# A change to a kernel

A Trainium2 kernel in Tile. Each change is traced through the code before it is run; then its result is given, and at the end why.

## The inputs

From the reference program:

~~~python
D_MODEL = 1024
BATCH = 1
SEQ = 1024
DEPTH = 1
DEC_BATCH = 8
DEC_SEQ = 1
PAST_LEN = 8192
PAGE_SIZE = 128
MIX_WIDTH = D_MODEL
POOL_WIDTH = MIX_WIDTH // 2
POOL_WINDOWS = (2, 4, 8, 16)
POOL_GROUPS = len(POOL_WINDOWS)
POOL_GROUP_WIDTH = POOL_WIDTH // POOL_GROUPS
POOL_BUF = max(POOL_WINDOWS) - 1
GLA_WIDTH = MIX_WIDTH - POOL_WIDTH
GLA_HEADS = 4
GLA_DV = GLA_WIDTH // GLA_HEADS
GLA_DK = GLA_DV // 2
GLA_KEY_WIDTH = GLA_HEADS * GLA_DK
GLA_GATE_RANK = 16
GLA_GATE_NORM = 16.0
GLA_CHUNK = 64
MEM_TOKENS = 256
MEM_HEADS = 4
MEM_HEAD_DIM = D_MODEL // MEM_HEADS
D_FF = 4 * D_MODEL
EPS = 1e-6
SPLITS = (POOL_WIDTH, POOL_WIDTH + GLA_KEY_WIDTH, POOL_WIDTH + 2 * GLA_KEY_WIDTH,
          POOL_WIDTH + 2 * GLA_KEY_WIDTH + GLA_WIDTH, POOL_WIDTH + 2 * GLA_KEY_WIDTH + 2 * GLA_WIDTH)
IN_COLS = POOL_WIDTH + 2 * GLA_KEY_WIDTH + 2 * GLA_WIDTH + GLA_GATE_RANK
kernel_name = 'hybrid_pool_gla_memxattn_step'
~~~

The reference program's inputs, by name, type and shape:

~~~text
x_prompt: float32 [1, 1024, 1024]
x_sample: float32 [8, 1, 1024]
state_pool: float32 [1, 8, 15, 512]
state_gla: float32 [1, 8, 4, 64, 128]
cache_mem_k: float32 [1, 8, 256, 4, 256]
cache_mem_v: float32 [1, 8, 256, 4, 256]
mem_prompt: float32 [1, 256, 1024]
norm_mix_g: float32 [1, 1024]
w_in: float32 [1, 1024, 2064]
w_forget_up: float32 [1, 16, 256]
b_forget: float32 [1, 256]
w_pool: float32 [1, 4, 128, 128]
pool_scale: float32 [1, 512]
gla_norm_g: float32 [1, 4, 128]
w_out: float32 [1, 1024, 1024]
mem_norm_g: float32 [1, 1024]
w_km: float32 [1, 1024, 1024]
w_vm: float32 [1, 1024, 1024]
norm_mem_g: float32 [1, 1024]
w_qm: float32 [1, 1024, 1024]
w_om: float32 [1, 1024, 1024]
norm_ffn_g: float32 [1, 1024]
w_up: float32 [1, 1024, 4096]
w_down: float32 [1, 4096, 1024]
norm_final_g: float32 [1024]
~~~

## The kernel

This version passes the check below. Parts that the changes do not touch are left out, as marked.

~~~python
from contextlib import ExitStack
import concourse.bass as bass
import concourse.tile as tile
from concourse import mybir
from concourse.masks import make_identity
from concourse._compat import with_exitstack
F32 = mybir.dt.float32
F32R = mybir.dt.float32r
AF = mybir.ActivationFunctionType
ALU = mybir.AluOpType
AX = mybir.AxisListType
PSUM = bass.MemoryType.PSUM
DRAM = bass.MemoryType.DRAM
P = 128
D = 1024
KC = D // P
TP = 1024
NB = 8
NT = TP + NB
NG = 3
GS = NT // NG
POOL_W = (2, 4, 8, 16)
NBUF = 15
GH = 4
DK = 64
DV = 128
NCH = TP // P
MT = 256
MC = MT // P
MH = 4
MD = 256
FF = 4096
FC = 4
FB = FF // (FC * P)
HA = 512
HB = NT - HA
# ... lines 37 to 46 stand in the diff
ATTN = ("g0 ..... V00 N ... k0 g1 ........ q0 g2 .. q1 .. S00 .... T00 g3 . S01 ..... C00 T01 s00 V04 . s02 . s06 "
        "s04 g4 .. k1 q2 C01 .. w0 z0 S10 .... q3 g5 p00 k2 S11 p01 q4 . s12 T10 .. s16 .. C10 s14 . T11 . x0 V10 "
        "s10 . g6 C11 q5 . s20 . w1 s24 .. z1 S20 p10 k3 V14 s26 .... T20 g7 .. S21 .... s22 . T21 . C20 q7 V20 q6 "
        "s32 S30 w2 V24 p11 C21 O0 .. s34 x1 z2 s30 T30 S31 p20 V30 C30 p21 s36 w3 T31 . x2 V34 z3 p30 ... C31 p31 "
        "x3 ..")
@with_exitstack
def body(ctx, tc, a, o):
    nc = tc.nc
    V, A, G, PE, SY = nc.vector, nc.scalar, nc.gpsimd, nc.tensor, nc.sync
    const = ctx.enter_context(tc.tile_pool(name="const", bufs=1))
    S = ctx.enter_context(tc.tile_pool(name="S", bufs=19))
    dr = ctx.enter_context(tc.tile_pool(name="dr", bufs=1, space=DRAM))
    tmp = ctx.enter_context(tc.tile_pool(name="tmp", bufs=4))
    front = ctx.enter_context(ExitStack())
    sm = front.enter_context(tc.tile_pool(name="sm", bufs=2))
    wp = front.enter_context(tc.tile_pool(name="wp", bufs=2))
    front_p = ctx.enter_context(ExitStack())
    mp = front_p.enter_context(tc.tile_pool(name="mp", bufs=2, space=PSUM))
    accp = front_p.enter_context(tc.tile_pool(name="accp", bufs=2, space=PSUM))
    BANKS = NG
    def slot(shape, dt=F32, name="slot"):
        return S.tile(shape, dt, tag="s", name=name)
    def T(name, n=NT):
        return tmp.tile([P, n], F32, tag="t", name=name)
    def f(x):
        return x.bitcast(F32)
    def g3(x):
# ... lines 74 to 87 stand in the diff
            pt = mp.tile([P, 4, P], F32, tag="m", name="ptg")
            PE.transpose(pt[:, 0, :n], grow, ident[:n, :n])
            V.tensor_copy(out=gcol, in_=pt[:, 0, :n])
        return turn
    gains_turn = gains("mem_norm_g")
    mem = slot([P, MC, D], F32, "mem")
    for c in range(MC):
        SY.dma_start(mem[:, c, :], a["mem_prompt"][0, c * P:(c + 1) * P, :])
    ident = const.tile([P, P], F32, name="ident")
    make_identity(nc, ident)
    ones = const.tile([P, P], F32R, name="ones")
    V.memset(f(ones), 1.0)
    expb = const.tile([P, 1], F32, name="expb")
    V.memset(expb, -0.5 * LN_SHIFT * LN2)
    mask = const.tile([P, P], F32, name="mask")
    V.memset(mask, 1.0)
    G.affine_select(out=mask, in_=mask, compare_op=ALU.is_ge, fill=0.0, base=0, pattern=[[1, P]], channel_multiplier=-1)
    icnt = const.tile([P, 16], F32, name="icnt")
    G.iota(icnt, pattern=[[1, 16]], base=1, channel_multiplier=0, allow_small_or_imprecise_dtypes=True)
    V.reciprocal(out=icnt, in_=icnt)
    NR = NB * NBUF
    selw = const.tile([P, 4, NB], F32, name="selw")
    for gi, w in enumerate(POOL_W):
        V.memset(selw[:, gi, :], 1.0 / w)
        G.affine_select(out=selw[:, gi, :], in_=selw[:, gi, :], compare_op=ALU.is_ge, fill=0.0,
                        base=-(16 - w), pattern=[[-NBUF, NB]], channel_multiplier=1)
        G.affine_select(out=selw[:, gi, :], in_=selw[:, gi, :], compare_op=ALU.is_ge, fill=0.0,
                        base=NBUF - 1, pattern=[[NBUF, NB]], channel_multiplier=-1)
    sel2 = const.tile([2 * NB, NB], F32, name="sel2")
    sel2b = const.tile([2 * NB, NB], F32, name="sel2b")
    for t, r in ((sel2, 0), (sel2b, NB)):
        V.memset(t, 1.0)
        G.affine_select(out=t, in_=t, compare_op=ALU.is_equal, fill=0.0, base=-r, pattern=[[-1, NB]],
                        channel_multiplier=1)
    V.tensor_tensor(out=sel2, in0=sel2, in1=sel2b, op=ALU.add)
    gains_turn()
    def split(dst_hi, dst_lo, src, scale=None, eng=None):
        if scale is None:
            A.copy(out=dst_hi, in_=src)
            (eng or V).tensor_tensor(out=dst_lo, in0=src, in1=f(dst_hi), op=ALU.subtract)
        else:
            A.activation(out=dst_hi, in_=src, func=AF.Copy, scale=scale)
            V.scalar_tensor_tensor(out=dst_lo, in0=src, scalar=scale, in1=f(dst_hi), op0=ALU.mult, op1=ALU.subtract)
    def two(t):
        return t[:, 0, :], t[:, 1, :]
    def load_w(src, name):
        n = src.shape[1]
        K = src.shape[0] // P
        sv = src.rearrange("(k p) c -> p k c", p=P)
        out = []
        for k in range(0, K, 4):
            raw = wp.tile([P, 4, n], F32, tag="raw", name=name, bufs=3)
            SY.dma_start(raw, sv[:, k:k + 4, :])
            hi = wp.tile([P, 4, n], F32R, tag="whi", name=name + "h", bufs=3)
            lo = wp.tile([P, 4, n], F32R, tag="wlo", name=name + "l", bufs=3)
            split(hi, lo, raw)
            out += [(hi[:, i, :], lo[:, i, :]) for i in range(4)]
        return out
    ALL = [(g * GS, g * GS + GS) for g in range(NG)]
    HALVES = [[(0, HA)], [(HA, HA + HB // 2), (HA + HB // 2, NT)]]
    def gemm_steps(src, X, name, cols=ALL):
        W = src if isinstance(src, list) else load_w(src, name)
        acc = accp.tile([P, BANKS, 512], F32, tag="acc", name="acc")
        yield acc[:, :len(cols), :cols[0][1] - cols[0][0]]
        for k in range(len(W)):
            hi, lo = W[k]
            for i, (w, j) in enumerate(((hi, 0), (hi, 1), (lo, 0))):
                for g, (c0, c1) in enumerate(cols):
                    PE.matmul(acc[:, g, :c1 - c0], w, X[k][j][:, c0:c1],
                              start=(k == 0 and i == 0), stop=(k == len(W) - 1 and i == 2))
            yield
    def gemm_chunk(src, X, name):
        it = gemm_steps(src, X, name)
        acc = next(it)
        for _ in it:
            pass
        return acc
    going = []
    def begin(src, X, name, n, done, *args, cols=ALL):
        assert not going
        it = gemm_steps(src, X, name, cols)
        going.append((it, next(it), [n], done, args))
    def step():
        it, acc, n, done, args = going[0]
        next(it)
        n[0] -= 1
        if n[0] == 0:
            going.clear()
            done(acc, *args)
    def rsqrt_(out, v, t):
        A.activation(out=t, in_=v, func=AF.Ln, scale=2.0 ** -LN_SHIFT)
        A.activation(out=out, in_=t, func=AF.Exp, scale=-0.5, bias=expb[:out.shape[0]])
        A.activation(out=t, in_=out, func=AF.Square)
        V.tensor_tensor(out=t, in0=t, in1=v, op=ALU.mult)
        A.activation(out=t, in_=t, func=AF.Copy, scale=-0.5, bias=1.5)
        V.tensor_tensor(out=out, in0=out, in1=t, op=ALU.mult)
    tn = sm.tile([P, 3, NCH + 1], F32, tag="tn", name="tn", bufs=1)
    V.memset(tn, 1.0)
    def spread(out, col, n):
        for t0 in range(0, n, 512):
            pt = mp.tile([P, 512], F32, tag="m", name="ptr")
            for t in range(t0, min(t0 + 512, n), P):
                m = min(P, n - t)
                dg = sm.tile([P, P], F32, tag="k05", name="dg")
                V.tensor_scalar(out=dg[:m, :m], in0=ident[:m, :m], scalar1=col[:m, t // P:t // P + 1], scalar2=None,
                                op0=ALU.mult)
                PE.matmul(pt[:, t - t0:t - t0 + m], f(ones)[:m], dg[:m, :m], start=True, stop=True)
            m = min(512, n - t0)
            A.copy(out=out[:, t0:t0 + m], in_=pt[:, :m])
    def tokens_rsqrt():
        V.tensor_scalar(out=tn[:, 1, :], in0=tn[:, 0, :], scalar1=1.0 / D, scalar2=EPS, op0=ALU.mult, op1=ALU.add)
        rsqrt_(tn[:, 0, :], tn[:, 1, :], tn[:, 2, :])
    def tokens_sum(ss, name):
        pt = accp.tile([P, BANKS, 512], F32, tag="acc", name="pts")
        for g in range(NG):
            PE.matmul(pt[:, g, :GS], f(ones), ss[:, g * GS:(g + 1) * GS], start=True, stop=True)
        v, t = T("v"), T("vt")
        r = sm.tile([P, NT], F32, tag="rbc", name=name, bufs=1)
        V.tensor_scalar(out=g3(v), in0=pt[:, :, :GS], scalar1=1.0 / D, scalar2=EPS, op0=ALU.mult, op1=ALU.add)
        rsqrt_(r, v, t)
        rr.append(r)
    def tokens_spread(name):
        r = sm.tile([P, NT], F32, tag="rbc", name=name, bufs=1)
        spread(r, tn[:, 0, :], NT)
        rr.append(r)
    rr = []
    class SumSq:
        def __init__(self):
            self.ss = T("ss")
            self.n = 0
        def add(self, x):
            if self.n == 0:
                A.activation(out=self.ss, in_=x, func=AF.Square)
            else:
                sq = T("sq")
                A.activation(out=sq, in_=x, func=AF.Square)
                eng = V if self.n == KC - 1 else G
                eng.tensor_tensor(out=self.ss, in0=self.ss, in1=sq, op=ALU.add)
            self.n += 1
    w_in = a["w_in"][0]
    UC, QC, KCC, VC, GC = 0, 4, 6, 8, 12
    mkT_d = dr.tile([P, KC, MT], F32, name="mkT_d")
    mv_d = dr.tile([P, MC, D], F32, name="mv_d")
    xd = dr.tile([KC, P, NT], F32, name="xd")
    mn = [slot([P, KC, MT], F32R, "mn%d" % j) for j in range(2)]
    mr = sm.tile([P, 3, MC], F32, tag="mr", name="mr", bufs=1)
    rm = sm.tile([P, MT], F32, tag="k1", name="rm")
    WK, H, FW, xt = {}, [], [], []
    def k_load(c):
        w = WK[c] = slot([P, 2, KC, P], F32R, "wk")
        src = a["w_km"][0][:, c * P:(c + 1) * P].rearrange("(k p) c -> p k c", p=P)
        for i in range(2):
# ... lines 240 to 246 stand in the diff
            SY.dma_start(t, a["x_prompt"][0, i * 2 * P:(i + 1) * 2 * P, :].rearrange("(c p) d -> p c d", p=P))
        else:
            t = slot([NB, D], F32, "xs")
            SY.dma_start(t, a["x_sample"][:, 0, :])
        xt.append(t)
    def x_square(i):
        if i < 4:
            for j in range(2):
                A.activation(out=T("junk", D), in_=xt[i][:, j, :], func=AF.Square,
                             accum_out=tn[:, 0, 2 * i + j:2 * i + j + 1])
        else:
            A.activation(out=T("junk", D)[:NB], in_=xt[i], func=AF.Square, accum_out=tn[:NB, 0, NCH:])
    def mem_square():
        for c in range(MC):
            A.activation(out=T("junk", D), in_=mem[:, c, :], func=AF.Square, accum_out=mr[:, 0, c:c + 1])
        V.tensor_scalar(out=mr[:, 0, :], in0=mr[:, 0, :], scalar1=1.0 / D, scalar2=EPS, op0=ALU.mult, op1=ALU.add)
        rsqrt_(mr[:, 1, :], mr[:, 0, :], mr[:, 2, :])
    def mem_turn(c):
        for k in range(0, KC, 4):
            pt = mp.tile([P, 4, P], F32, tag="m", name="ptm")
            for kk in range(4):
                PE.transpose(pt[:, kk, :], mem[:, c, (k + kk) * P:(k + kk + 1) * P], ident)
            ms = slice(c * P, (c + 1) * P)
            mg = T("mg", 4 * P).rearrange("p (k n) -> p k n", k=4)
            V.tensor_tensor(out=mg, in0=pt, in1=gv["mem_norm_g"][:, k:k + 4].unsqueeze(2).broadcast_to([P, 4, P]),
# ... lines 272 to 278 stand in the diff
                PE.matmul(acc[:, 0, :MT], w[:, x, k, :], mn[y][:, k, :], start=(k == 0 and q == 0),
                          stop=(k == KC - 1 and q == 2))
        WK[c] = acc
    def k_scale(c):
        V.tensor_tensor(out=mkT[:, c, :], in0=WK.pop(c)[:, 0, :MT], in1=rm, op=ALU.mult)
    def k_turn(c):
        pt = mp.tile([P, 2, MT], F32, tag="m", name="ptk")
        for m in range(MC):
            PE.transpose(pt[:, 0, m * P:(m + 1) * P], mkT[:, c, m * P:(m + 1) * P], ident)
        A.copy(out=mk_tok[:, :, c * P:(c + 1) * P], in_=pt[:, 0, :].rearrange("p (m n) -> p m n", m=MC))
    def x_chunk(k):
        xT = T("xT")
        acc = accp.tile([P, BANKS, 512], F32, tag="acc", name="ptx")
        for t in range(NCH):
            PE.transpose(acc[:, t // 4, (t % 4) * P:(t % 4 + 1) * P], xt[t // 2][:, t % 2, k * P:(k + 1) * P], ident)
        PE.transpose(acc[:, 2, :NB], xt[4][:, k * P:(k + 1) * P], ident[:NB, :NB])
        V.tensor_copy(out=xT, in_=acc.rearrange("p g n -> p (g n)")[:, :NT])
        h = slot([P, 2, NT], F32R, "h%d" % k)
        split(h[:, 0, :], h[:, 1, :], xT, g_mix[:, k:k + 1])
        A.dma_start(xd[k], xT)
        H.append(two(h))
    def f_load():
        fraw = sm.tile([P, KC, 16], F32, tag="k05", name="fraw")
        with nc.allow_non_contiguous_dma(reason="16 columns"):
            SY.dma_start(fraw, w_in[:, 2048:2064].rearrange("(k p) c -> p k c", p=P))
        for k in range(0, KC, 4):
            t = sm.tile([P, 4, P], F32R, tag="k2", name="fw")
            V.memset(f(t), 0.0)
            split(t[:, :, 0:16], t[:, :, 16:32], fraw[:, k:k + 4, :])
            FW.extend(t[:, i, :] for i in range(4))
    def f_part(k):
        if k == 0:
            FW.append(accp.tile([P, BANKS, 512], F32, tag="acc", name="accf"))
        for j in range(2):
            for g in range(NG):
                PE.matmul(FW[KC][:, g, :GS], FW[k], H[k][j][:, g * GS:(g + 1) * GS],
                          start=(k == 0 and j == 0), stop=(k == KC - 1 and j == 1))
    def run(steps):
        for w in steps.split():
            if w[0] == ".":
                for _ in w:
                    step()
            else:
                STEPS[w[0]](*map(int, w[1:]))
    STEPS = {'l': k_load, 'x': x_load, 'q': x_square, 'S': mem_square, 'm': mem_turn, 'K': k_chunk, 'e': k_scale,
# ... lines 324 to 336 stand in the diff
    SY.dma_start(mkT_d, mkT)
    SY.dma_start(o["mk"][0, 0].rearrange("(c p) h d -> p c (h d)", p=P), mk_tok)
    misc = slot([P, 2 * NT], F32, "misc")
    vst = misc[:NB, 256:768]
    sp, pout = misc[:NR, 768:1280], misc[:NBUF + NB, 1280:1792]
    wfu = misc[:32, 1792:2048]
    flow = T("flow")
    V.tensor_tensor(out=g3(flow[:32]), in0=acc[:32, :, :GS], in1=g3(r1[:32]), op=ALU.mult)
    for i in range(2):
        SY.dma_start(wfu[16 * i:16 * i + 16], a["w_forget_up"][0])
    SY.dma_start(sp, a["state_pool"][0].rearrange("b j c -> (b j) c"))
    for b in range(NB):
        SY.dma_start(o["pool_s"][0, b, 0:NBUF - 1, :], sp[b * NBUF + 1:(b + 1) * NBUF, :])
    w_down = a["w_down"][0].rearrange("(j k p) c -> p j k c", j=2, p=P)
    UK = FF // (4 * P)
    wsd = {n: dr.tile([KC, P, UK, P], F32, name="wsd" + n) for n in "21"}
    def down_sums(u):
        m, k0 = u // 4, 4 * (u % 4)
        ws = slot([P, 3, 4, P], F32, "ws")
        for x, (i, j) in enumerate(((1, 0), (0, 0), (1, 1))):
            c0 = (i * KC // 2 + m) * P
            SY.dma_start(ws[:, x], w_down[:, j, k0:k0 + 4, c0:c0 + P])
        for x, n in enumerate("21"):
            V.tensor_tensor(out=ws[:, x], in0=ws[:, x], in1=ws[:, 2], op=ALU.add)
            SY.dma_start(wsd[n][u // 2][:, k0 % UK:k0 % UK + 4, :], ws[:, x])
    sums = list(range(2 * KC))
    def win(c, name):
        acc = gemm_chunk(w_in[:, c * P:(c + 1) * P], H, name)
        down_sums(sums.pop(0))
        return acc
    Z = slot([P, 2, NT], F32, "Z")
    Y = slot([P, 2, NT], F32, "Y")
    fs = sm.tile([P, 2, NB], F32, tag="fs", name="fs", bufs=1)
    ce = sm.tile([P, 2, NCH, 2], F32, tag="ce", name="ce", bufs=1)
    em = sm.tile([P, 2, NCH], F32, tag="em", name="em", bufs=1)
    elm = sm.tile([P, 2, NCH], F32, tag="elm", name="elm", bufs=1)
    el = sm.tile([P, 2, NCH], F32, tag="el", name="el", bufs=1)
    E1, E2 = Y, Z
    def forget():
        keep = T("keep", TP)
        V.memset(keep, 1.0)
        V.memset(keep.rearrange("p (n t) -> p n t", t=64)[:, :, 0:1], 0.0)
        for p in range(2):
            acc = accp.tile([P, BANKS, 512], F32, tag="acc", name="accz")
            for g in range(NG):
                PE.matmul(acc[:, g, :GS], wfu[:, p * P:(p + 1) * P], flow[:32, g * GS:(g + 1) * GS], start=True, stop=True)
            V.tensor_scalar(out=g3(Z[:, p, :]), in0=acc[:, :, :GS], scalar1=b_f[:, p:p + 1], scalar2=None, op0=ALU.add)
        V.scalar_tensor_tensor(out=Y, in0=Z, scalar=-1.0, in1=Z, op0=ALU.mult, op1=ALU.max)
        A.activation(out=Y, in_=Y, func=AF.Exp, scale=-1.0)
        A.activation(out=Y, in_=Y, func=AF.Ln, bias=1.0)
        V.scalar_tensor_tensor(out=Z, in0=Z, scalar=0.0, in1=Y, op0=ALU.min, op1=ALU.subtract)
        A.activation(out=fs, in_=Z[:, :, TP:], func=AF.Exp, scale=1.0 / 16)
        for q in range(2):
            V.tensor_tensor_scan(Y[:, q, :TP], keep, Z[:, q, :TP], 0.0, ALU.mult, ALU.add)
        zb = Y[:, :, :TP].rearrange("p q (n two t) -> p q n two t", t=64, two=2)
        V.tensor_copy(out=ce, in_=zb[:, :, :, :, 63])
        for q in range(2):
            V.tensor_tensor(out=zb[:, q, :, 0, :], in0=zb[:, q, :, 0, :],
                            in1=ce[:, q, :, 0:1].broadcast_to([P, NCH, 64]), op=ALU.subtract)
        A.activation(out=em, in_=ce[:, :, :, 0], func=AF.Exp, scale=1.0 / 16)
        A.activation(out=elm, in_=ce[:, :, :, 1], func=AF.Exp, scale=1.0 / 16)
        V.tensor_tensor(out=el, in0=em, in1=elm, op=ALU.mult)
        A.activation(out=E2[:, :, :TP], in_=Y[:, :, :TP], func=AF.Exp, scale=-1.0 / 16)
        A.activation(out=E1[:, :, :TP], in_=Y[:, :, :TP], func=AF.Exp, scale=1.0 / 16)
    PAD = 16
    PL = [slot([P, 2, NT], F32, "pl%d" % i) for i in range(2)]
    win_s = sm.tile([P, 4, NB], F32, tag="wins", name="win_s", bufs=1)
    ul = sm.tile([P, 4, NBUF + NB], F32, tag="ul", name="ul", bufs=1)
    def pool_in(gi):
        acc = win(UC + gi, "wu")
        U = T("U", PAD + NT)
        V.memset(U[:, :PAD], 0.0)
        V.tensor_tensor(out=g3(U[:, PAD:]), in0=acc, in1=g3(r1), op=ALU.mult)
        V.tensor_copy(out=ul[:, gi, :], in_=U[:, PAD + TP - NBUF:PAD + NT])
        return U
    def pool_win(gi, U):
        w = POOL_W[gi]
        s_, n, i = U, 1, 0
        ab = [T("W%d" % i, PAD + NT) for i in range(min(2, gi + 1))]
        while n < w:
            d_ = ab[i % 2]
            lo_ = 2 * n - 1
            G.tensor_tensor(out=d_[:, lo_:PAD + TP], in0=s_[:, lo_:PAD + TP], in1=s_[:, lo_ - n:PAD + TP - n], op=ALU.add)
            s_, n, i = d_, 2 * n, i + 1
        pl = PL[gi // 2][:, gi % 2, :]
        V.scalar_tensor_tensor(out=pl[:, w - 1:TP], in0=s_[:, PAD + w - 1:PAD + TP], scalar=1.0 / w,
                               in1=U[:, PAD + w - 1:PAD + TP], op0=ALU.mult, op1=ALU.subtract)
        V.tensor_tensor(out=pl[:, :w - 1], in0=s_[:, PAD:PAD + w - 1], in1=icnt[:, :w - 1], op=ALU.mult)
        V.tensor_tensor(out=pl[:, :w - 1], in0=pl[:, :w - 1], in1=U[:, PAD:PAD + w - 1], op=ALU.subtract)
        V.scalar_tensor_tensor(out=pl[:, TP:NT], in0=U[:, PAD + TP:PAD + NT], scalar=1.0 / w - 1.0, in1=win_s[:, gi, :],
                               op0=ALU.mult, op1=ALU.add)
    M = [None] * KC
    def pool_out(gi):
        ptp = mp.tile([P, 4, P], F32, tag="m", name="ptp")
        PE.transpose(ptp[:NBUF + NB, 0, :], ul[:, gi, :], ident)
        V.tensor_copy(out=pout[:, gi * P:(gi + 1) * P], in_=ptp[:NBUF + NB, 0, :])
        pr = slot([P, 2, NT], F32R, "pr")
        split(pr[:, 0, :], pr[:, 1, :], PL[gi // 2][:, gi % 2, :])
        w2 = wpool[gi]
        acc = accp.tile([P, BANKS, 512], F32, tag="acc", name="accp")
        for q, (x, y) in enumerate(((0, 0), (0, 1), (1, 0))):
            for g in range(NG):
                PE.matmul(acc[:, g, :GS], w2[x], pr[:, y, g * GS:(g + 1) * GS], start=(q == 0), stop=(q == 2))
        t = slot([P, 2, NT], F32R, "mp%d" % gi)
        split(g3(t[:, 0, :]), g3(t[:, 1, :]), acc[:, :, :GS], psc[:, gi:gi + 1])
        M[gi] = two(t)
    kinv, qd = [], []
    ks = sm.tile([P, 2, NB], F32, tag="ks", name="ks", bufs=1)
    qs = sm.tile([P, 2, NB, 2], F32, tag="qs", name="qs", bufs=1)
    V.memset(qs, 0.0)
    def keys(p):
        if p == 0:
            kinv.append(slot([P, 2, TP], F32, "kinv"))
        acc = win(KCC + p, "wk")
        t = T("kt")
        V.tensor_tensor(out=g3(t), in0=acc, in1=g3(r1), op=ALU.mult)
        G.tensor_tensor(out=kinv[0][:, p, :], in0=t[:, :TP], in1=E2[:, p, :TP], op=ALU.mult)
        V.tensor_copy(out=ks[:, p, :], in_=t[:, TP:])
    def queries(p):
        if p == 0:
            qd.append(slot([P, 2, TP], F32, "qd"))
        acc = win(QC + p, "wq")
        t = T("qt")
        V.scalar_tensor_tensor(out=g3(t), in0=acc, scalar=DK ** -0.5, in1=g3(r1), op0=ALU.mult, op1=ALU.mult)
        G.tensor_tensor(out=qd[0][:, p, :], in0=t[:, :TP], in1=E1[:, p, :TP], op=ALU.mult)
        for i in range(2):
            r = slice(64 * i, 64 * i + 64)
            V.tensor_copy(out=qs[r, p, :, i], in_=t[r, TP:])
    gt = []
    def gates(h):
        if h % 2 == 0:
            gt.append(slot([P, 2, NT], F32, "gt%d" % (h // 2)))
        acc = win(GC + h, "wg")
        t = T("g")
        e = T("ge")
        V.tensor_tensor(out=g3(t), in0=acc, in1=g3(r1), op=ALU.mult)
        A.activation(out=e, in_=t, func=AF.Exp, scale=-1.0)
        A.activation(out=e, in_=e, func=AF.Copy, bias=1.0)
        V.reciprocal(out=e, in_=e)
        V.scalar_tensor_tensor(out=gt[h // 2][:, h % 2, :], in0=t, scalar=g_gla[:, h:h + 1], in1=e,
                               op0=ALU.mult, op1=ALU.mult)
    vtok = []
    def values(h):
        if h == 0:
            vtok.extend(slot([P, 4, GH * DV], F32, "vtok%d" % i) for i in range(2))
        acc = win(VC + h, "wv")
        t = T("vt")
        V.tensor_tensor(out=g3(t), in0=acc, in1=g3(r1), op=ALU.mult)
        return t
    def values_turn(h, t):
        for i in range(2):
            pt = mp.tile([P, 4, P], F32, tag="m", name="ptv")
            for j in range(4):
                c = 4 * i + j
                PE.transpose(pt[:, j, :], t[:, c * P:(c + 1) * P], ident)
            A.copy(out=vtok[i][:, :, h * DV:(h + 1) * DV], in_=pt)
        pt = mp.tile([P, 4, P], F32, tag="m", name="ptvs")
        PE.transpose(pt[:NB, 0, :], t[:, TP:], ident)
        V.tensor_copy(out=vst[:, h * DV:(h + 1) * DV], in_=pt[:NB, 0, :])
    pts = mp.tile([P, 4, P], F32, tag="m", name="ptw")
    for gi in range(4):
        PE.matmul(pts[:, gi, :NB], sp[:, gi * P:(gi + 1) * P], selw[:NR, gi, :], start=True, stop=True)
    V.tensor_copy(out=win_s, in_=pts[:, :, :NB])
    U = pool_in(3)
    forget()
    pool_win(3, U)
    U = pool_in(2)
    pool_win(2, U)
    U = pool_in(1)
    pool_win(1, U)
    keys(0)
    keys(1)
    queries(0)
    queries(1)
    kinv, qd = kinv[0], qd[0]
    gates(0)
# ... lines 513 to 526 stand in the diff
    qzs = [zb_[:, 1, i, :].rearrange("p (q two n) -> p q two n", q=2, two=2) for i in range(2)]
    G.memset(zb_, 0.0)
    st_ = misc[:, 0:256].rearrange("p (q n) -> p q n", q=2)
    V.memset(st_, 0.0)
    stz = sm.tile([P, 2, 2, DV], F32, tag="zz", name="stz", bufs=1)
    V.memset(stz, 0.0)
    Mo = [[slot([P, 2, NT], F32R, "mo%d%d" % (i, j)) for j in range(2)] for i in range(2)]
    for h in range(GH):
        M[4 + h] = (Mo[h // 2][0][:, h % 2, :], Mo[h // 2][1][:, h % 2, :])
    GA, GK, GO = {}, {}, {}
    def half(h):
        return h // 2, slice(64 * (h % 2), 64 * (h % 2) + 64)
    def gla1(c):
        cs = slice(c * P, (c + 1) * P)
        acc = GA[c] = accp.tile([P, BANKS, 512], F32, tag="acc", name="accg")
        qz = qzs[c % 2]
        for i in range(2):
            r = slice(64 * i, 64 * i + 64)
            G.tensor_copy(out=qz[r, :, i, :], in_=qd[r, :, cs])
        pss = acc[:, 0, :].rearrange("p (h n) -> p h n", h=GH)
        for p in range(2):
            PE.transpose(acc[:, 2, p * P:(p + 1) * P], kinv[:, p, cs], ident)
        kt = GK[c] = sm.tile([P, 2 * P], F32, tag="k1", name="ktok")
        A.copy(out=kt, in_=acc[:, 2, :2 * P])
        for p in range(2):
            PE.matmul(pss[:, 2 * p:2 * p + 2, :], kinv[:, p, cs], qz[:, p], start=True, stop=True)
        sb = sbufs[c % 2]
        V.tensor_tensor(out=sb[:64], in0=pss[:64], in1=mask[:64].unsqueeze(1).broadcast_to([64, GH, P]), op=ALU.mult)
        V.tensor_tensor(out=sb[64:, :, 64:], in0=pss[64:, :, 64:],
                        in1=mask[64:, 64:].unsqueeze(1).broadcast_to([64, GH, 64]), op=ALU.mult)
    def gla2(c):
        cs = slice(c * P, (c + 1) * P)
        acc, kt, sb = GA[c], GK.pop(c), sbufs[c % 2]
        vt = vtok[c // 4][:, c % 4, :]
        psu = acc[:, 2, 2 * P:].rearrange("p (q n) -> p q n", q=2)
        for h in range(GH):
            p, r = half(h)
            PE.matmul(psu[r, p, :], kt[:, h * DK:(h + 1) * DK], vt[:, h * DV:(h + 1) * DV], start=True, stop=True)
        for h in range(GH):
            p, r = half(h)
            V.tensor_scalar(out=stz[r, p, h % 2, :], in0=st_[r, p, :], scalar1=em[r, p, c:c + 1], scalar2=None,
                            op0=ALU.mult)
        pso = acc[:, 1, :].rearrange("p (h n) -> p h n", h=GH)
        for p in range(2):
            PE.matmul(pso[:, 2 * p:2 * p + 2, :], qd[:, p, cs], stz[:, p], start=True, stop=False, skip_group_check=True)
            for h in (2 * p, 2 * p + 1):
                PE.matmul(pso[:, h, :], sb[:, h, :], vt[:, h * DV:(h + 1) * DV], start=False, stop=True,
                          skip_group_check=True)
        for p in range(2):
            u = sm.tile([P, DV], F32, tag="k05", name="u")
            V.tensor_scalar(out=u, in0=psu[:, p, :], scalar1=elm[:, p, c:c + 1], scalar2=None, op0=ALU.mult)
            V.scalar_tensor_tensor(out=st_[:, p, :], in0=st_[:, p, :], scalar=el[:, p, c:c + 1], in1=u,
                                   op0=ALU.mult, op1=ALU.add)
    def gla3(c):
        acc = GA.pop(c)
        pso = acc[:, 1, :].rearrange("p (h n) -> p h n", h=GH)
        ob = GO[c] = sm.tile([P, GH, P], F32, tag="k2", name="ob")
        rn = sm.tile([P, 3, GH], F32, tag="rn", name="rn")
        for h in range(GH):
            A.activation(out=ob[:, h, :], in_=pso[:, h, :], func=AF.Square, accum_out=rn[:, 0, h:h + 1])
        V.tensor_scalar(out=rn[:, 0, :], in0=rn[:, 0, :], scalar1=1.0 / DV, scalar2=EPS, op0=ALU.mult, op1=ALU.add)
        rsqrt_(rn[:, 1, :], rn[:, 0, :], rn[:, 2, :])
        for h in range(GH):
            A.activation(out=ob[:, h, :], in_=pso[:, h, :], func=AF.Copy, scale=rn[:, 1, h:h + 1])
    def gla4(c):
        cs = slice(c * P, (c + 1) * P)
        ob = GO.pop(c)
        pto = mp.tile([P, GH, P], F32, tag="m", name="ptog")
        for h in range(GH):
            PE.transpose(pto[:, h, :], ob[:, h, :], ident)
        om = sm.tile([P, GH, P], F32, tag="k2", name="om")
        for i in range(2):
            V.tensor_tensor(out=om[:, 2 * i:2 * i + 2, :], in0=pto[:, 2 * i:2 * i + 2, :], in1=gt[i][:, :, cs], op=ALU.mult)
            split(Mo[i][0][:, :, cs], Mo[i][1][:, :, cs], om[:, 2 * i:2 * i + 2, :])
    mv_out = {}
    def mv_unit(n):
        c, k0 = n // 4, 2 * (n % 4)
        if k0 == 0:
            mv_out["acc"] = mp.tile([P, MC, 256], F32, tag="m", name="accv")
        acc = mv_out["acc"]
        raw = wp.tile([P, 2, 256], F32, tag="raw", name="wvm", bufs=3)
        SY.dma_start(raw, a["w_vm"][0][k0 * P:(k0 + 2) * P, c * 256:(c + 1) * 256].rearrange("(k p) c -> p k c", p=P))
        hi = wp.tile([P, 2, 256], F32R, tag="whi", name="wvmh", bufs=3)
        lo = wp.tile([P, 2, 256], F32R, tag="wlo", name="wvml", bufs=3)
        split(hi, lo, raw)
# ... lines 612 to 625 left out
    def sample_state(*ps):
# ... lines 627 to 629 left out
        for p in ps:
# ... lines 631 to 635 left out
            for b in range(NB):
                V.tensor_scalar(out=vb[:, b, :], in0=vb[:, b, :], scalar1=ks[:, p, b:b + 1], scalar2=None, op0=ALU.mult)
# ... lines 638 to 640 left out
    def sample_out():
        pto = mp.tile([P, 2, NB, 2], F32, tag="m", name="pto")
# ... lines 643 to 646 left out
        V.tensor_copy(out=osm[:, 0].rearrange("p (q h) b -> p q h b", q=2), in_=pto.rearrange("p q b h -> p q h b"))
        A.activation(out=osm[:, 1], in_=osm[:, 0], func=AF.Square)
        ptn = mp.tile([P, GH, NB], F32, tag="m", name="ptn")
        PE.matmul(ptn, f(ones), osm[:, 1], start=True, stop=True)
        V.tensor_scalar(out=osm[:, 1], in0=ptn, scalar1=1.0 / DV, scalar2=EPS, op0=ALU.mult, op1=ALU.add)
        rsqrt_(osm[:, 2], osm[:, 1], osm[:, 3])
        V.tensor_tensor(out=osm[:, 0], in0=osm[:, 0], in1=osm[:, 2], op=ALU.mult)
        for i in range(2):
            hh = slice(2 * i, 2 * i + 2)
            V.tensor_tensor(out=osm[:, 0, hh], in0=osm[:, 0, hh], in1=gt[i][:, :, TP:], op=ALU.mult)
            split(Mo[i][0][:, :, TP:], Mo[i][1][:, :, TP:], osm[:, 0, hh])
# ... lines 658 to 661 left out
    X0 = {}
    def x0_load(c):
        X0[c] = T("x0")
        SY.dma_start(X0[c], xd[c])
    def out_done(acc, c, i):
        if c not in X0:
# ... lines 668 to 670 left out
        x0 = X0.pop(c)
        V.tensor_tensor(out=g3(x0), in0=acc, in1=g3(x0), op=ALU.add)
        SY.dma_start(xd[c], x0)
# ... lines 674 to 676 left out
        split(h[:, 0, :], h[:, 1, :], x0, g_nm[:, c:c + 1])
        if c == 0:
            ss1.append(SumSq())
        ss1[0].add(x0)
        HM.append(two(h))
    units = list(range(16))
    STEPS = {'a': gla1, 'b': gla2, 'n': gla3, 't': gla4, 'm': lambda: mv_unit(units.pop(0)), 'P': pool_out,
             'o': out_half, 'v': lambda: values_turn(3, t), 's': sample_state, 'x': sample_out}
# ... lines 685 to 698 left out
        V.tensor_reduce(out=mx[:rows, :n], in_=ps, op=ALU.max, axis=AX.X, negate=True)
# ... lines 700 to 702 left out
        V.reciprocal(out=su[:rows, :n], in_=su[:rows, :n])
        for i in range(n):
            V.tensor_scalar(out=p[:, i, :], in0=p[:, i, :], scalar1=su[:rows, i:i + 1], scalar2=None, op0=ALU.mult)
    pz = sm.tile([P, 2, NB, MC, 2 * NB], F32R, tag="zz", name="pz", bufs=1)
# ... lines 707 to 722 left out
    def sample_p(h):
        pts = mp.tile([P, 2, MT], F32, tag="m", name="ptss")
        for m in range(MC):
            PE.transpose(pts[:NB, 0, m * P:(m + 1) * P], ssc[:, h, m * NB:(m + 1) * NB], ident)
        pss = sm.tile([NB, 1, MT], F32, tag="k1", name="pss")
# ... lines 728 to 730 left out
    def load_kv(h):
        kvr = tmp.tile([P, 2, 2, MT], F32, tag="t", name="kvr")
        SY.dma_start(kvr[:, 0], mkT_d[:, 2 * h:2 * h + 2, :])
        SY.dma_start(kvr[:, 1], mv_d[:, :, h * MD:(h + 1) * MD])
        KV[h] = slot([P, 2, 2, 2, MT], F32R, "kv")
        split(KV[h][:, 0], KV[h][:, 1], kvr)
    SV, SP = {}, {}
    def sample_v4(h, *b4s):
        for b4 in b4s:
# ... lines 740 to 743 left out
            for bb in (0, 2):
                vs = SV[h, b4 + bb] = slot([P, 2, 2, MC, MD], F32R, "vs")
                for b in range(2):
                    split(vs[:, 0, b], vs[:, 1, b], vt[:, bb + b])
    def sample_pt(h):
        pss = SP.pop(h)
        pzf = pz[h % 2].rearrange("p b m r -> p (b m r)")
        ptt = mp.tile([P, 2, MT], F32, tag="m", name="ptt")
# ... lines 752 to 758 left out
    def sample_pv(h, part):
        if part == 0:
            SP[h] = mp.tile([P, 2, MT], F32, tag="m", name="psv")
# ... lines 762 to 772 left out
        V.tensor_copy(out=cs_, in_=psv[:2 * NB, 0, :])
        ptc = mp.tile([P, 2, MT], F32, tag="m", name="ptc")
# ... lines 775 to 777 left out
        V.tensor_copy(out=VS[h], in_=ptc[:, :, :NB])
    def queries_mem(c):
        begin(a["w_qm"][0][:, c * P:(c + 1) * P], HM, "wqm", KC, queries_done, c)
    def queries_done(acc, c):
        t = T("qm")
        V.scalar_tensor_tensor(out=g3(t), in0=acc, scalar=MD ** -0.5, in1=g3(rr[-1]), op0=ALU.mult, op1=ALU.mult)
        qh = slot([P, 2, NT], F32R, "q%d" % c)
        split(qh[:, 0, :], qh[:, 1, :], t)
        Q.append(two(qh))
        qsm[c] = sm.tile([P, NB], F32, tag="qsm", name="qsm")
        V.tensor_copy(out=qsm[c], in_=t[:, TP:])
    qsm = {}
    def sample_q(c):
        pt = mp.tile([P, 4, P], F32, tag="m", name="ptq")
        PE.transpose(pt[:NB, 0, :], qsm.pop(c), ident)
        qt = sm.tile([NB, P], F32, tag="k05", name="qt")
        V.tensor_copy(out=qt, in_=pt[:NB, 0, :])
        SY.dma_start(qdr[c // 2, :, (c % 2) * P:(c % 2 + 1) * P], qt)
    C, PP, PT = {}, {}, {}
    def scores(h, tt):
        acc = accp.tile([P, BANKS, 512], F32, tag="acc", name="accsc")
# ... lines 799 to 807 left out
        pp = tmp.tile([P, 4, MT], F32, tag="t", name="pp")
        softmax_rows(pp, av, 4, "p")
        PP[h, tt] = pp
    def turn(h, tt):
        pp = PP.pop((h, tt))
        pT = PT[h, tt] = slot([P, 2, MC, 512], F32R, "pT")
        for m in range(MC):
            pt = mp.tile([P, 4, P], F32, tag="m", name="ptpp")
            for i in range(4):
                PE.transpose(pt[:, i, :], pp[:, i, m * P:(m + 1) * P], ident)
            split(pT[:, 0, m, :], pT[:, 1, m, :], pt.rearrange("p i n -> p (i n)"))
    def context(h, tt):
        pT = PT.pop((h, tt))
        acc = accp.tile([P, BANKS, 512], F32, tag="acc", name="accpv")
# ... lines 822 to 827 left out
        for j in range(2):
# ... lines 829 to 832 left out
            split(hi[:, ts_], lo[:, ts_], acc[:, j, :])
    def sample_ctx(h):
        for j in range(2):
            hi, lo = C[2 * h + j]
            split(hi[:, TP:], lo[:, TP:], VS[h][:, j, :])
    STEPS = {'g': queries_mem, 'N': lambda: tokens_sum(ss1.ss, "r2"), 'q': sample_q, 'k': load_kv, 'S': scores,
# ... lines 839 to 849 left out
    def ctx_done(acc, c, half):
# ... lines 851 to 856 left out
        xg = x.rearrange("p (g n) -> p g n", g=acc.shape[1])
        V.tensor_tensor(out=xg, in0=acc, in1=xg, op=ALU.add)
# ... lines 859 to 861 left out
        else:
            sq = T("sq2")[:, cs]
            A.activation(out=sq, in_=x, func=AF.Square)
            eng = V if c == KC - 1 else G
            eng.tensor_tensor(out=ss2[:, cs], in0=ss2[:, cs], in1=sq, op=ALU.add)
    def norm(half):
        if not r3:
            r3.append(sm.tile([P, NT], F32, tag="rbc", name="r3", bufs=1))
        pt = accp.tile([P, BANKS, 512], F32, tag="acc", name="pts3")
# ... lines 871 to 875 left out
        V.tensor_scalar(out=v.rearrange("p (g n) -> p g n", g=len(cols)), in0=pt[:, :len(cols), :n // len(cols)],
                        scalar1=1.0 / D, scalar2=EPS, op0=ALU.mult, op1=ALU.add)
# ... lines 878 to 880 left out
        V.scalar_tensor_tensor(out=x, in0=x, scalar=g_ffn[:, c:c + 1], in1=r3[0][:, TH[half]],
                               op0=ALU.mult, op1=ALU.mult)
# ... lines 883 to 887 left out
    def t_split(name, kk, src):
# ... lines 889 to 891 left out
        n = src.shape[1]
        split(t[:, kk % 2, 0, :n], t[:, kk % 2, 1, :n], src)
# ... lines 894 to 898 left out
    def t_rest(kk):
# ... lines 900 to 903 left out
        t = T("t1")[:, :HB]
        V.tensor_tensor(out=t[:, :HA], in0=b12[:, :HA], in1=b11, op=ALU.subtract)
        V.tensor_copy(out=t[:, HA:], in_=b12[:, HA:])
        t_split("5", kk, t)
        t_split("3", kk, b22)
        t = T("t3")[:, :HB]
        V.tensor_tensor(out=t, in0=b22, in1=b12, op=ALU.subtract)
        t_split("7", kk, t)
        V.tensor_tensor(out=t[:, :HA], in0=t[:, :HA], in1=b11, op=ALU.add)
        t_split("6", kk, t)
        V.tensor_tensor(out=t[:, :HA], in0=t[:, :HA], in1=b21, op=ALU.subtract)
        t_split("4", kk, t[:, :HA])
    def w_split(src):
        hi = wp.tile([P, HK, P], F32R, tag="whi", name="wuph", bufs=3)
        lo = wp.tile([P, HK, P], F32R, tag="wlo", name="wupl", bufs=3)
        split(hi, lo, src)
# ... lines 920 to 932 left out
        A.activation(out=t, in_=t, func=AF.Relu)
        A.activation(out=t, in_=t, func=AF.Square)
    def first_products(m):
        acc = accp.tile([P, BANKS, 512], F32, tag="acc", name="acc12")
        product([(acc[:, 0, :HA], 0, HA)], load_w(w_up_block(0, 0, m), "wup"), "1")
        if m % 4 == 0:
            P1.append(slot([P, 4, HB], F32, "p1"))
            G.memset(P1[-1][:, :, HA:], 0.0)
        p1, c11 = P1[-1][:, m % 4, :HA], T("c11", HA)
        A.copy(out=p1, in_=acc[:, 0, :HA])
        product([(acc[:, 1, :HA], 0, HA)], load_w(w_up_block(0, 1, m), "wup"), "2")
        V.tensor_tensor(out=c11, in0=acc[:, 1, :HA], in1=p1, op=ALU.add)
        relu2(c11)
        A.dma_start(fd["2"][m], c11)
    def other_products(m):
# ... lines 948 to 956 left out
        s1 = wp.tile([P, HK, P], F32, tag="raw", name="s1", bufs=3)
        V.tensor_tensor(out=s1, in0=w4[:, 2], in1=w4[:, 3], op=ALU.add)
        V.tensor_tensor(out=w4[:, 2], in0=w4[:, 0], in1=w4[:, 2], op=ALU.subtract)
        V.tensor_tensor(out=w4[:, 0], in0=s1, in1=w4[:, 0], op=ALU.subtract)
        V.tensor_tensor(out=w4[:, 1], in0=w4[:, 1], in1=w4[:, 0], op=ALU.subtract)
# ... lines 962 to 965 left out
        va, ta = both(accp.tile([P, BANKS, 512], F32, tag="acc", name="acc67"))
        product(ta, w_split(w4[:, 0]), "6")
        V.tensor_tensor(out=g2(c12), in0=va, in1=g2(p1), op=ALU.add)
        vc, tc_ = both(accp.tile([P, BANKS, 512], F32, tag="acc", name="acc53"))
        product(tc_, w_split(s1), "5")
        A.copy(out=g2(c22), in_=vc)
        d = mp.tile([P, 512], F32, tag="m", name="acc4")
        product([(d, 0, HA)], w_split(w4[:, 3]), "4")
        G.memset(b11[:, HA:], 0.0)
        SY.dma_start(b11[:, :HA], fd["2"][m])
        product(ta, w_split(w4[:, 2]), "7", first=False)
        V.tensor_tensor(out=g2(u3), in0=va, in1=g2(p1), op=ALU.add)
        V.tensor_tensor(out=c22, in0=u3, in1=c22, op=ALU.add)
        V.tensor_tensor(out=u3[:, :HA], in0=u3[:, :HA], in1=d, op=ALU.subtract)
        product(tc_, w_split(w4[:, 1]), "3", first=False)
        V.tensor_tensor(out=g2(c12), in0=vc, in1=g2(c12), op=ALU.add)
# ... lines 982 to 986 left out
        f7, f1, f3 = w[:, :HA], w[:, HB:2 * HB], w[:, 2 * HB:3 * HB]
        V.tensor_tensor(out=f7, in0=b21, in1=b22[:, :HA], op=ALU.add)
        G.dma_start(fd["7"][m], f7)
        V.tensor_tensor(out=f1, in0=b11, in1=b22, op=ALU.add)
        G.dma_start(fd["1"][m], f1)
        V.tensor_tensor(out=b21, in0=b21, in1=b11[:, :HA], op=ALU.subtract)
        G.dma_start(fd["4"][m], b21)
        relu2(b12)
        V.tensor_tensor(out=f3, in0=b12, in1=b22, op=ALU.subtract)
        G.dma_start(fd["3"][m], f3)
        V.tensor_tensor(out=b12, in0=b12, in1=b11, op=ALU.add)
        G.dma_start(fd["6"][m], b12)
    run(ATTN)
    front_p.close()
    mp = ctx.enter_context(tc.tile_pool(name="mpd", bufs=2, space=PSUM, reuse_waits="tile"))
    accp = ctx.enter_context(tc.tile_pool(name="accpd", bufs=3, space=PSUM, reuse_waits="tile"))
    BANKS = 2
# ... lines 1004 to 1020 left out
    def factor_split(n, t):
        ff = slot([P, 2, 2, t.shape[2]], F32R, "F" + n)
        split(ff[:, 0], ff[:, 1], t)
# ... lines 1024 to 1031 left out
    sm = ctx.enter_context(tc.tile_pool(name="smd", bufs=2, reuse_waits="tile"))
    wp = ctx.enter_context(tc.tile_pool(name="wpd", bufs=2, reuse_waits="tile"))
# ... lines 1034 to 1044 left out
    def factor(n, j):
        w = width(n)
        if n == "2":
            t = wp.tile([P, 2, w], F32, tag="raw", name="fac2", bufs=4)
# ... lines 1049 to 1052 left out
    def down_w(n, blocks, op, m, q, keep=False):
# ... lines 1054 to 1059 left out
        raw = []
        for b in blocks or [None]:
            raw.append(wp.tile([P, UK, P], F32, tag="raw", name="wdn", bufs=4))
# ... lines 1063 to 1066 left out
            SY.dma_start(raw[-1], src)
        if op is not None:
            V.tensor_tensor(out=raw[0], in0=raw[0], in1=raw[1], op=op)
        split(hi, lo, raw[0])
# ... lines 1071 to 1080 left out
    def down_acc(n):
        if width(n) == HA:
            acc = mp.tile([P, 512], F32, tag="m", name="accd")
            return acc, [(acc, 0, HA)]
        acc = accp.tile([P, 2, 512], F32, tag="acc", name="accd2")
        return acc[:, :, :HB // 2], [(acc[:, g, :HB // 2], g * HB // 2, (g + 1) * HB // 2) for g in range(2)]
    def down_add(acc, outs, m):
        for i, j, op in outs:
            if len(acc.shape) == 2:
# ... lines 1090 to 1101 left out
    def finish(t):
        n = min(P, NT - t * P)
        pt = accp.tile([P, 2, 512], F32, tag="acc", name="pty")
# ... lines 1105 to 1108 left out
        A.activation(out=y, in_=pt[:n], func=AF.Square, accum_out=sc[:, 0:1])
        V.tensor_scalar(out=sc[:, 1:2], in0=sc[:, 0:1], scalar1=1.0 / D, scalar2=EPS, op0=ALU.mult, op1=ALU.add)
        rsqrt_(sc[:, 2:3], sc[:, 1:2], sc[:, 3:4])
        V.scalar_tensor_tensor(out=y, in0=pt[:n], scalar=sc[:, 2:3], in1=gfin[:n], op0=ALU.mult, op1=ALU.mult)
        SY.dma_start(rows(t), y)
    def x2_load(i, j, m):
        if m == 0:
            X[i, j] = slot([P, MD_, HB], F32, "x%d%d" % (i, j))
            if j == 0:
                G.memset(X[i, j][:, :, HA:], 0.0)
# ... lines 1119 to 1143 left out
        acc, to = down_acc(n)
# ... lines 1145 to 1152 left out
    def last_part(g, m):
        acc = mp.tile([P, 512], F32, tag="m", name="accl")[:, :HA // 2]
# ... lines 1155 to 1158 left out
        V.tensor_tensor(out=x, in0=x, in1=acc, op=ALU.add)
# ... lines 1160 to 1170 left out
    last = [accp.tile([P, 2, 512], F32, tag="acc", name="ptl") for _ in range(2)]
# ... lines 1172 to 1182 left out
    end = mp.tile([P, 4, P], F32, tag="m", name="ptend")
# ... lines 1184 to 1186 left out
    V.tensor_scalar(out=sc[:, 1, :2], in0=sc[:, 0, :2], scalar1=1.0 / D, scalar2=EPS, op0=ALU.mult, op1=ALU.add)
# ... lines 1188 to 1197 left out
_INS = ['x_prompt', 'x_sample', 'state_pool', 'state_gla', 'cache_mem_k', 'cache_mem_v', 'mem_prompt',
        'norm_mix_g', 'w_in', 'w_forget_up', 'b_forget', 'w_pool', 'pool_scale', 'gla_norm_g', 'w_out',
        'mem_norm_g', 'w_km', 'w_vm', 'norm_mem_g', 'w_qm', 'w_om', 'norm_ffn_g', 'w_up', 'w_down', 'norm_final_g']
# ... lines 1201 to 1211 left out
def kernel(**inputs):
# ... lines 1213 to 1215 left out
    nc = build({n: inputs[n].shape for n in _INS})
    r = run_bass_kernel_spmd(nc, [arrays], core_ids=[0])
    return tuple(r.results[0][f"out_{n}"] for n, _ in _OUTS)
~~~

## The check

Each version is built for the chip and then run in the instruction-level simulator with its race detector on. The run must end, and the outputs must be finite and agree with the reference within bounds. A version can fail by a data race, a semaphore race, a deadlock, NaN or inf, wrong values, a read of memory that it has not written, or a refusal by the build. The simulator fills memory that was never written with NaN and refuses most reads of bytes that still belong to an earlier tile. Tile gives a tile its slot at its first write; tiles of one tag take their slots in the order in which the code first writes them, while other ready work may be reordered; a deadlock over slots is found when the kernel is built. The race detector takes semaphore waits and drains, with what follows from them, as order. Queue order serves between TensorE's matmuls and transposes, except in the row-tile case below; on another engine it does not order a compute instruction's write after an earlier compute instruction's read, whatever the distance. It also counts as data races, when nothing orders them, two engines on one PSUM bank and 32-partition quadrant, reads included; two matmuls from different row tiles of one tiling mode into one bank and quadrant; and two Pool instructions in which different Q7 cores both read or both write the same 16 partitions, the cores being counted from each operand's start partition. A wait on an engine's compute instruction covers its earlier compute instructions. Most reads of SBUF or PSUM bytes last written under another tensor's name are refused, padding included.

## Change 1, to the kernel above

~~~diff
--- before.py
+++ after.py
@@ -37,10 +37,10 @@
 EPS = 1e-6
 LN_SHIFT = 44
 LN2 = 0.6931471805599453
-START_A = "m0 l1 m1 l0 x0 x1 x2"
-START_B = "l2 K0 S q0 R x3 K1 x4 K2 l3 e0 t0 e1 l4 L q1 e2 t1"
-START_C = ("q2 X0 X1 l5 K3 X2 X3 q4 f0 K4 K5 e3 e4 e5 l6 t2 X4 q3 f1 K6 t4 f2 N l7 K7 f3 f4 X5 e7 X6 f5 t3 t7 r f6 e6 "
-           "t5 X7 t6 f7")
+START_A = "m0 m1 l0 l1 l2 x0"
+START_B = "K0 S l3 x1 K1 R l4 K2 x2 K3 e0 e1 l5 x3"
+START_C = ("e2 K4 l6 x4 e3 q0 K5 t0 l7 e4 t1 K6 q1 e5 t2 K7 L q2 t3 e6 X0 q3 e7 X1 t4 X2 q4 N t5 f0 X3 f1 t6 X4 f2 t7 "
+           "X5 f3 r X6 f4 f5 X7 f6 f7")
 GLA = ("P0 m a0 P2 v b0 m n0 m P3 m m P1 o0 m a1 t0 a2 . b1 n1 . m b2 a3 . m n2 m s0 s1 . b3 o1 m ... t1 n3 m m . "
        "o2 a4 t2 b4 t3 . n4 m ... a5 o3 m b5 .... n5 a6 o4 b6 t4 t5 m . n6 . a7 x . m . b7 o5 ... n7 . o6 .... t6 "
        "o7 . t7 ...")
@@ -74,14 +74,14 @@
         return x.rearrange("p (g n) -> p g n", g=NG)
     A.preload_act_table_set("natural_log_exp_and_others")
     gv = {}
-    def gains(*names):
+    def gains(*names, eng=SY):
         rows = [a[nm][0] if nm == "gla_norm_g" else a[nm][0].rearrange("(c p) -> c p", p=P) for nm in names]
         n = sum(r.shape[0] for r in rows)
         grow = sm.tile([n, P], F32, tag="k05", name="grow")
         gcol = const.tile([P, n], F32, name="gcol" + names[0])
         i = 0
         for nm, r in zip(names, rows):
-            SY.dma_start(grow[i:i + r.shape[0]], r)
+            eng.dma_start(grow[i:i + r.shape[0]], r)
             gv[nm] = gcol[:, i:i + r.shape[0]]
             i += r.shape[0]
         def turn():
@@ -240,7 +240,7 @@
             ks = slice(4 * i, 4 * i + 4)
             raw = wp.tile([P, 4, P], F32, tag="raw", name="wkm", bufs=3)
             SY.dma_start(raw, src[:, ks])
-            split(w[:, 0, ks], w[:, 1, ks], raw, eng=(V, G)[i])
+            split(w[:, 0, ks], w[:, 1, ks], raw)
     def x_load(i):
         if i < 4:
             t = slot([P, 2, D], F32, "xt%d" % i)
@@ -272,7 +272,10 @@
                             op=ALU.mult)
             split(mn[0][:, k:k + 4, ms], mn[1][:, k:k + 4, ms], mg)
     def k_chunk(c):
-        acc = mp.tile([P, 2, MT], F32, tag="m", name="acck")
+        if c in (1, 2):
+            acc = accp.tile([P, BANKS, 512], F32, tag="acc", name="acck3")
+        else:
+            acc = mp.tile([P, 2, MT], F32, tag="m", name="acck")
         w = WK.pop(c)
         for k in range(KC):
             for q, (x, y) in enumerate(((0, 0), (0, 1), (1, 0))):
@@ -324,13 +327,13 @@
              't': k_turn, 'X': x_chunk, 'L': f_load, 'f': f_part, 'R': lambda: spread(rm, mr[:, 1, :], MT),
              'N': tokens_rsqrt, 'r': lambda: tokens_spread("r1")}
     run(START_A)
-    gains_turn = gains("norm_mix_g", "norm_mem_g", "norm_ffn_g", "b_forget", "pool_scale", "gla_norm_g")
-    gains_turn()
+    gains_turn = gains("norm_mix_g", "norm_mem_g", "norm_ffn_g", "b_forget", "pool_scale", "gla_norm_g", eng=A)
     g_mix, g_nm, g_ffn = gv["norm_mix_g"], gv["norm_mem_g"], gv["norm_ffn_g"]
     b_f, psc, g_gla = gv["b_forget"], gv["pool_scale"], gv["gla_norm_g"]
     mkT = slot([P, KC, MT], F32, "mkT")
     mk_tok = slot([P, MC, D], F32, "mk_tok")
     run(START_B)
+    gains_turn()
     run(START_C)
     acc = FW[KC]
     r1 = rr.pop()
@@ -513,14 +516,14 @@
     t = values(0)
     gates(1)
     values_turn(0, t)
+    gates(2)
     t = values(1)
+    gates(3)
+    values_turn(1, t)
+    t = values(2)
     U = pool_in(0)
-    values_turn(1, t)
+    values_turn(2, t)
     pool_win(0, U)
-    gates(2)
-    t = values(2)
-    gates(3)
-    values_turn(2, t)
     t = values(3)
     zb_ = slot([P, 2, 2, 4 * P], F32, "zb")
     sbufs = [zb_[:, 0, i, :].rearrange("p (h n) -> p h n", h=GH) for i in range(2)]
~~~

### Trace

1. The hunks in order.
- `START_A/B/C`: the same steps, reordered. Among the tags they touch are `s` (19 slots), `t` (4), `k05`, `k1`, `raw`, `m` (2 PSUM slots) and `acc` (2).
- `gains(..., eng=SY)`: the issuing queue of the `grow` loads becomes a parameter.
- `k_load`: both subtracts of `split` go to `V`.
- `k_chunk`: for c in (1, 2) the accumulator comes from tag `acc` instead of `m`.
- The second `gains` loads through `A`. `gains_turn()` moves after `START_B`, which touches `k05`, `m` and `gcol`.
- The projections are reordered: `gates`, `values`, `pool_in(0)`. This touches tags `t`, `s`, `acc` and `m`.

2. Step completeness and Python state.
- l0 to l7, K0 to K7, e0 to e7, t0 to t7, x0 to x4, q0 to q4, X0 to X7 and f0 to f7 each appear once and in index order, so `xt` and `H` are appended correctly.
- For each c the order is l, K, e, t. For example l3 K3 fall in B and e3 t3 in C; l7, K7, e7, t7 fall in C.
- `R` follows `S` and precedes e0, which reads `rm`.
- `X0` reads `xt[0..4]`, and x4 is earlier. `N` follows q4, `r` follows `N`, and `L` precedes f0. Each f_k follows X_k.
- `g_mix` is first read in X0, which is traced after `gains_turn()`.

3. Tag `m`, 2 slots. Does an allocation wait on a tile whose last reader needs that allocation?
- A: four `ptm`, each read at once.
- B: K0 takes a slot and holds it until e0. K1 goes to `acc`.
- `R` takes `ptr` in the second slot, and `A.copy(out=out[:, t0:t0 + m], in_=pt[:, :m])` frees it.
- K2 goes to `acc`. K3 takes the second slot, so K0 and K3 fill both.
- e0 needs `rm`, already produced, and the `mkT` slot. It then frees K0.
- `ptg` in `gains_turn()` takes that slot and its copy frees it.
- C: K4 (held: K3, K4), e3 frees. K5 (K4, K5).

4. The sequence is `K5 t0 l7 e4`.
- `ptk` of t0 is a third `m` tile while K4 and K5 are held. K4 is freed by e4, which is traced after t0.
- e4 is `V.tensor_tensor(out=mkT[:, c, :], in0=WK.pop(c)[:, 0, :MT], in1=rm, ...)`. It allocates nothing: `mkT` got its slot at e0.
- e4 writes `mkT[:, 4, :]`, while t0 reads `mkT[:, 0, ...]`. Even if dependencies were held per tile, t0's reads would then precede e4's write, so this needs checking.
- The old order has the same structure at `K2 l3 e0`, but there e0 precedes t0. It also has `K3 X2 ... K4 K5 e3`, where K5 is a third tile waiting on the later e3.
- So an allocation waiting on a later-traced reader is resolved by reordering, provided e4 does not depend on t0.
- The byte ranges differ: chunk 4 is elements 1024 to 1279 of each row, chunk 0 is 0 to 255. There is no true hazard, so e4 is ready work on VectorE and may run first.
- If the builder did join them, e5 would be blocked likewise and a cycle would follow. The Trainium skill does not say how finely SBUF tiles are tracked.
- The kernel's `split(w[:, 0, ks], ...)` pattern does not decide this either. It stays a residual risk, with no fault shown by the printed lines.

5. The rest of tag `m`.
- After e4 the held set is K5. t0 runs and frees, t1 runs and frees.
- K6 (K5, K6), e5, t2, K7 (K6, K7).
- `t3` comes before `e6`, the same shape as step 4. e6 needs only K6 and `rm`, which frees one slot.
- l7 needs `raw`, not held behind t0, and an `s` slot, which `w7` takes only after `mk_tok`, first written in t0; e4 does not need l7. After e7 all later tiles of `START_C` are transient.

6. Tag `acc`, 2 slots.
- K1 and K2 fill both, and e1 (B) and e2 (C start) free them. The next user is X0, much later.
- The `accf` tile is held from f0 to the `flow` multiply, and X3 to X7 rotate through the other slot, each freed by its `tensor_copy`.
- `acc[:, 0, :MT]` on `[128, 3, 512]` is 256 fp32 inside bank 0. The first matmul has `start=True`, and `k_scale` reads the same slice.

7. Tag `k05`, 2 slots.
- The second `grow` has 8+8+8+2+4+4 = 34 rows, and is now held through B.
- `R` allocates two `dg` tiles for MT = 256. They run through the one remaining slot, each freed by its matmul into `ptr`.
- The first `grow` was freed by the earlier turn. `fraw` comes in C, after `gains_turn()`.
- For `k1`, `rm` is alone in this phase.
- A plain fp32 load from the ACT queue is legal. The Trainium skill, "DMA: Bandwidth & Descriptors", treats ACT as HWDGE like SP, and there is no cast here.

8. Tag `s`, 19 slots, in first-write order.
- mem 1, mn0 and mn1 3, w0 to w2 6, xt0 7. mem frees after S.
- With nothing else freed: w3 8, xt1 9, w4 10, xt2 11, mkT 12, w5 13, xt3 14, w6 15, xs 16, mk_tok 17, w7 18.
- Every `w` and mem free before X0. What remains is mn 2, xt 5, mkT, mk_tok, so 9. Eight `h` tiles bring it to 17, under 19.

9. Tag `t`, 4 slots, in the last hunk. `values` returns `vt`, which is held until `values_turn`.
- vt0, gates(1) g and ge: 3 live. `values_turn(0)` frees vt0.
- gates(2) uses 2, both transient. vt1 plus gates(3) gives 3. The turn frees vt1.
- vt2, then U: 2 live. The turn frees vt2. `pool_win(0)` adds one `W0` (`min(2, 1)`). vt3 is held to step `v`.
- The name `t` still holds `values(3)` when `values_turn(3, t)` runs.

10. Tag `s` in the last hunk.
- `gt1` is now first written at gates(2), after `vtok0/1` (written in `values_turn(0)`), as before. It now comes before `pool_win(0)`.
- `pool_win(0)` writes `PL[0]`, whose slot was already taken by `pool_win(1)`. The first-write order of the tag is therefore unchanged.
- `win` is still called 16 times in total against `sums` of 16, in a different order, and `down_sums` indexes by its own counter.
- `gt[h // 2]` for h = 3 follows the append at h = 2.

11. The `k_load` subtract on `V` reads `raw` and `f(dst_hi)` from partition 0 and writes F32R. This is the form the i = 0 half used, and `load_w` uses it too. The dependency from `A.copy` is an ordinary read-after-write, and the arithmetic is unchanged.

12. Weighing. No value, index or operand fault was found. All slot counts fit, except the two transient overcommits of `m` at `K5 t0` and `K7 ... t3`. Those are the riskiest points. They close on the `k_scale` line, which needs no new slot and writes `mkT[:, c, :]` apart from the chunk `k_turn` reads, so it can run ahead. The possible fault is a build-time slot deadlock if that reordering is blocked. The forecast is a pass.

Verdict before the run: it passes the check (chance of passing: 82 in 100).

### Result

The version passed the check. It also gave the right result on a Trainium2 chip.

## Why change 1 passed

A near version deadlocked:

~~~text
DeadlockException: Deadlock detected!
Tile pz_4259 (needed by I-4260, InstMemset from kernel.py::710) is waiting for a slot of tag 'zz' of pool 'sm' (bufs=1); all of that tag's slots are held by stz_2479.
Tile dg_283 (needed by I-284, InstTensorScalarPtr from kernel.py::192) is waiting for a slot of tag 'k05' of pool 'sm' (bufs=2); all of that tag's slots are held by dg_280, grow_197.
Tile ptr_279 (needed by I-282, InstMatmult from kernel.py::194) is waiting for a slot of tag 'm' of pool 'mp' (bufs=2); all of that tag's slots are held by acck_207, acck_254.
[cut]
~~~

From that version to this one:

~~~diff
--- before.py
+++ after.py
@@ -273,5 +273,5 @@
             split(mn[0][:, k:k + 4, ms], mn[1][:, k:k + 4, ms], mg)
     def k_chunk(c):
-        if c in (2, 3):
+        if c in (1, 2):
             acc = accp.tile([P, BANKS, 512], F32, tag="acc", name="acck3")
         else:
~~~

The fragile place is tag `m` (`bufs=2`) in `START_B`, at `K0 S l3 x1 K1 R ... K2 x2 K3 e0`. The rule comes from the code: `k_chunk` holds its accumulator until `k_scale`, and `k_scale` reads `rm`, which `spread` fills through a `ptr` tile of the same tag `m`. So `ptr` must get a slot while at most one `acck` is held.

With `if c in (2, 3):` K0 and K1 both take `m`. The message shows this: `ptr_279` waits on `m`, "held by acck_207, acck_254", which are K0 and K1, the only `acck` tiles written before `R`. Their readers e0 and e1 need `rm`, and `rm` needs `ptr`, which closes the cycle. `dg_283` follows from it: `dg_280` is freed only by its matmul into `ptr`, and `grow_197` is held until `gains_turn()`, whose `ptg` also needs `m`. The `pz_4259` wait is likely just downstream. The build found the deadlock, so no program reached a chip.

With `if c in (1, 2):` K1 goes to `acc`, only K0 holds `m` at `R`, `ptr` is filled and copied out, and K3 then takes the freed slot. Later, at `K5 t0 l7 e4` and `K7 L q2 t3 e6`, `ptk` waits for a later-written reader, but that reader needs no new slot and runs ahead.

The trace in hindsight. Step 3 decided it: K1 goes to `acc`, so `R` finds the second `m` slot. Step 12 ranked `K5 t0` riskiest, whereas the near run shows the break at `R`.

Step 4 says the old order "has the same structure at `K2 l3 e0`". That is true: there K0 and K1 hold `m`, and K2 is a third tile waiting on the later e0. The step missed the closer parallel right after it, `t0 e1`. K1 and K2 are held, t0's `ptk` waits on the later e1, and e1 writes `mkT[:, 1, :]` while t0 reads chunk 0. The passing old kernel thus already had the shape that step 4 left as a residual risk.

The build's success settles step 4's doubt: e4 and e6 were not tied behind t0 and t3. Step 8's 17 recounts correctly; its 18 still counts mem, which frees after S. Step 10 is wrong that the first-write order of tag `s` is unchanged: each `win` also takes a `ws` tile of that tag in `down_sums`, and `gt1` is now first written two `ws` tiles earlier. This did no harm.

To carry over. When steps are reordered so that a PSUM accumulator is held until a later reader, list what that reader needs and check that each of those producers can still get a slot of the same tag while the held tiles occupy it.
